# A change to a kernel

A Trainium2 kernel in raw Bass. Each change is traced through the code before it is run; then its result is given, and at the end why.

## The inputs

From the reference program:

~~~python
D_MODEL = 1024
BATCH = 1
SEQ = 1024
DEPTH = 1
DEC_BATCH = 8
DEC_SEQ = 16
PAST_LEN = 1024
CHUNK = 64
GMLP_CHUNK = 128
GMLP_WIDTH = D_MODEL // 2
GMLP_HEADS = 4
GMLP_HEAD_DIM = GMLP_WIDTH // GMLP_HEADS
SSM_WIDTH = D_MODEL - GMLP_WIDTH
SSM_GROUP = 16
SSM_GROUPS = SSM_WIDTH // SSM_GROUP
SSM_STATE = 64
MIX_WIDTH = GMLP_WIDTH + SSM_WIDTH
IN_WIDTH = 2 * GMLP_WIDTH + SSM_WIDTH
N_EXPERTS = 16
N_EXPERT_GROUPS = 4
EXPERTS_PER_GROUP = N_EXPERTS // N_EXPERT_GROUPS
TOP_K = 2
D_EXPERT = D_MODEL // 2
EPS = 1e-6
DT_MIN = 1e-3
DT_MAX = 1e-1
kernel_name = 'hybrid_gmlp_s5_moe_stream_step'
F32 = jnp.float32
~~~

The reference program's inputs, by name, type and shape:

~~~text
x_prompt: float32 [1, 1024, 1024]
x_sample: float32 [8, 16, 1024]
c_prompt: float32 [1, 1024]
c_sample: float32 [8, 1024]
state_s5_re: float32 [1, 8, 32, 64]
state_s5_im: float32 [1, 8, 32, 64]
w_ada: float32 [1, 1024, 6144]
b_ada: float32 [1, 6144]
g_norm_mix: float32 [1, 1024]
g_norm_ffn: float32 [1, 1024]
w_in: float32 [1, 1024, 1536]
gmlp_v_gain: float32 [1, 512]
gmlp_w_spatial: float32 [1, 4, 128, 128]
gmlp_b_spatial: float32 [1, 4, 128]
s5_a_re: float32 [1, 32, 64]
s5_a_im: float32 [1, 32, 64]
s5_log_dt: float32 [1, 32]
s5_b_re: float32 [1, 32, 64, 16]
s5_b_im: float32 [1, 32, 64, 16]
s5_c_re: float32 [1, 32, 16, 64]
s5_c_im: float32 [1, 32, 16, 64]
s5_d: float32 [1, 32, 16]
s5_w_glu: float32 [1, 512, 512]
s5_b_glu: float32 [1, 512]
w_out: float32 [1, 1024, 1024]
w_router: float32 [1024, 16]
b_router: float32 [16]
w_gate: float32 [1, 16, 1024, 512]
w_up: float32 [1, 16, 1024, 512]
w_down: float32 [1, 16, 512, 1024]
g_final: float32 [1024]
~~~

## The kernel

This version passes the check below. Parts that the changes do not touch are left out, as marked.

~~~python
import math
from contextlib import ExitStack
import concourse.bass as bass
from concourse import mybir
ALU = mybir.AluOpType
ACT = mybir.ActivationFunctionType
AX = mybir.AxisListType
F32 = mybir.dt.float32
I32 = mybir.dt.int32
BF16 = mybir.dt.bfloat16
F32R = mybir.dt.float32r
P = 128
D = 1024
KD = D // P
SEQ, DB, DS = 1024, 8, 16
NT = (SEQ + DB * DS) // P
TP = SEQ // P
TOK = NT * P
NC = 1 + DB
GW = D // 2
GH = 4
KG = GW // P
SG, SQ, SS = 32, 16, 64
PR = SG // 2
L = 8
CH = TOK // L
CP = SEQ // L
SB = 2
NE, NG, EG = 16, 4, 4
DE = D // 2
KE = DE // P
BN = 192
HB = BN // 2
CAP = TOK
ROUNDS = CAP // BN
EXTRA = 2 * TOK // (BN + 1)
MAXB = NE + EXTRA
LROWS = (MAXB + 1) * BN
SLOTS, SLW = 2 * KE + KE, D
EPS = 1e-6
PI = math.pi
TWO_PI_HI = 6.28125
TWO_PI_MID = 0.0019340515136718750
TWO_PI_LO = 2 * math.pi - TWO_PI_HI - TWO_PI_MID
assert CAP % BN == 0 and L * SQ == P
def hybrid_step(nc, x_prompt, x_sample, c_prompt, c_sample, state_re, state_im, w_ada, b_ada, g_mix, g_ffn,
# ... lines 47 to 50 left out
    with ctx:
        def sb(name, shape, dt=F32):
            return ctx.enter_context(nc.sbuf_tensor(name, shape, dt))
        def sem(name):
            return ctx.enter_context(nc.semaphore(name))
        ctx.enter_context(nc.allow_non_contiguous_dma(reason="small parameter tables"))
        ub_d = nc.dram_tensor("ub_scratch", (GW, L, CH), F32).ap()
        y_d = nc.dram_tensor("y_scratch", (GW, L, CH), F32).ap()
        h2_d = nc.dram_tensor("h2_scratch", (TOK, D), F32).ap()
        list_d = nc.dram_tensor("list_scratch", (LROWS, 1), I32).ap()
        ys_d = nc.dram_tensor("expert_rows", (MAXB * BN, D), F32).ap()
# ... lines 62 to 69 left out
        def area(region, start, *shape, parts=P):
            n = math.prod(shape)
            a = off[region] + start
            flat = arena[0:parts, a:a + n]
            if len(shape) == 1:
                return flat
            names = ["i", "j", "k", "l"][:len(shape)]
            return flat.rearrange("p (" + " ".join(names) + ") -> p " + " ".join(names),
                                  **dict(zip(names[1:], shape[1:])))
        ring = area("RW", 0, 3, KD, 512)
        hT = area("RA", 0, KD, TOK)
        H = area("RA", 0, 2, PR, CH)
        Y = area("RA", 4608, SG, CH)
        dtmp = area("RC", 0, SG, SQ)
        uT = area("RB", 0, KG, TOK)
        vn = area("RC", 0, NT, GW)
        bT = area("RC", 0, KG, TOK)
        ubT = area("RD", 0, 2, L, CH)
        U = area("RE", 0, SG, CH)
        yT = area("RE", 0, KG, L * CH)
        W = area("RF", 0, 2, PR, L + 1, SQ)
        X1 = area("RE", 0, NT, D)
        MT = area("RG", 0, SG, P)
# ... lines 93 to 96 left out
        crow = area("RB", 768, 4, P)
        wsrow = area("RB", 1280, GH, P)
        junk_x = area("RB", 2304, 512).bitcast(BF16)
        junk_h = area("RA", 5120, 512).bitcast(BF16)
        zi = area("RB", 2816, LROWS // P).bitcast(I32)
        zf = area("RT", 2048, 512)
        vgain = area("RD", 1536, GW)
        bsp = area("RD", 512, GH, P)
        smp = area("RT", 1024, 6, PR, DB)
        cc = area("RT", 2048, 2, PR, SQ)
        arows = area("RD", 1024, 512, parts=NC)
        EH = area("RT", 512, 2, PR, SS)
# ... lines 109 to 112 left out
        KT = area("RE", 0, SG, P, parts=SQ)
# ... lines 114 to 117 left out
        gfb = area("RD", 0, 2, D)
# ... lines 119 to 125 left out
        XR = area("RB", 0, 2, D, parts=HB)
        OUT = area("RB", 2048, 2, D, parts=HB)
# ... lines 128 to 131 left out
        def rounded(name, region, start, *shape, dt=F32R):
            return nc.alloc_sbuf_tensor_at(name, [P, *shape], dt, offset=arena_at + 4 * (off[region] + start))
# ... lines 134 to 136 left out
                for n in range(SLOTS)]
        x_hl = rounded("x_hl", "RC", 0, KD, 2, BN)
        he_hl = rounded("he_hl", "RT", 0, 2, KE, HB + P)
        SLICE_ORDER = [("gate", 0), ("up", 0), ("gate", 1), ("up", 1), ("gate", 2), ("up", 2), ("gate", 3), ("up", 3)] \
            + [("down", f) for f in range(KE)]
        YA = area("RW", 0, 4, 2, D)
        fin = area("RW", 8192, 2, D)
        gfin = area("RG", 0, D)
        rt = area("RC", 0, 16, NT * NE)
        ident = sb("ident", [P, P])
        tri = sb("tri", [P, P], BF16)
        ones = sb("ones", [P, P], BF16)
        modT = sb("modT", [P, 48, NC])
# ... lines 150 to 154 left out
        LP = sb("LP", [P, 2, PR, L + 1])
        LR = sb("LR", [P, 2, PR, L])
# ... lines 157 to 181 left out
        B = [ctx.enter_context(nc.psum_tensor(f"bank{i}", [P, 512], F32)) for i in range(8)]
        names = ("ys_zero idx_seen wide_in ws_zero ld_gain ld_vec ld_s5 ld_c ld_mlp ld_x0 ld_x1 ld_x2 ld_x3 ld_w0 ld_w1 ld_w2 ld_xres ld_gates "
                 "consts zeroed cols_t cond_t s5_t ws_t cond_done cT_done w_table kt_ps kt_sb kt_done mt_placed "
                 "ada_rows ada_ps ada_sb am_done sq_done x_rs x_norm x_used xt_ps ht_sb_v ht_sb_s ring_used ub_ps ub_sb ub_out0 ub_out1 u_in "
                 "v_ps v_gelu v_done v_out uu_ps u_sb e_done g_nat g_ps g_sb v5_ps v5_used h_done ws_done "
                 "mix_ps mix_sb y_ps y_sb y_out y_in glu_ps sig_sb b_done bc_ps bc_sb wo_ps wo_used x1_done ss_done rs_done "
                 "h2_rows h2_out0 h2_out1 h2t_ps h2t_sb lg_ps exp_done e_in oh_done pre_ps pos_done list_zero scat tab_done "
                 "idx_in rows_in xt2_ps xt2_sb gate_done up_done he_full silu_done he_done w_used hi_done lo_done xh_done down_ps out_sb out_d rows_free "
                 "comb_in0 comb_in1 comb_in2 comb_in3 comb_used comb_scaled fin_ss fin_rs fin_done y_done0 y_done1 fs_t fs_sb fs_out chain_v chain_s chain_g chain_p smp wdiag "
                 "x_scale e_out dt_in mg_in ang_in cs_in stats_v std_v ldq mod_all").split()
        S = {n: sem(n) for n in names}
        LDS = [sem(f"ld_slice{n}") for n in range(SLOTS)]
        block = ctx.enter_context(nc.Block())
        def chained(eng, s):
            count = [0]
            def link(ins):
                count[0] += 1
                ins.then_inc(s, 1)
                eng.wait_ge(s, count[0])
            return link
        def cols(w, c):
            return w.rearrange("(k p) n -> p k n", p=P)[:, :, c * 512:(c + 1) * 512]
        ORDER = [("ada", c) for c in range(4)] + [("in", 2), ("in", 1), ("in", 0)] \
            + [("ada", c) for c in range(4, 12)] + [("glu", 0), ("out", 0), ("out", 1)]
        WSRC = {"ada": w_ada[0], "in": w_in[0], "glu": w_glu[0], "out": w_out[0]}
        place = {item: n for n, item in enumerate(ORDER)}
        LDW = [S["ld_w0"], S["ld_w1"], S["ld_w2"]]
        def arrived(eng, item):
            n = place[item]
            eng.wait_ge(LDW[n % 3], 16 * (n // 3 + 1))
            return ring[:, n % 3]
        def ada_bank(c):
            return B[(4 if c < 4 else 0) + c % 2]
        x_rows = x_prompt[0].rearrange("(t p) d -> t p d", p=P)
        xs_rows = x_sample.rearrange("b s d -> (b s) d")
        def x_tile(t):
            return x_rows[t] if t < TP else xs_rows
        def c_rows(eng, r, c_in):
            for h in range(2):
                for gg in range(8):
                    src = c_in[0, 16 * h + 2 * gg:16 * h + 2 * gg + 2].rearrange("a q p -> q a p")
                    eng.dma_start(crow[16 * gg:16 * gg + 16, 2 * r + h].rearrange("q (a p) -> q a p", a=2), src).then_inc(S["ld_c"], 16)
        @block.sync
        def _(sp):
            sp.dma_start(rows[0:8, 0], c_prompt.rearrange("a (k p) -> (a k) p", p=P)).then_inc(S["ld_vec"], 16)
            sp.dma_start(rows[8:72, 0], c_sample.rearrange("a (k p) -> (a k) p", p=P)).then_inc(S["ld_vec"], 16)
            sp.dma_start(rows[0:48, 1], b_ada.rearrange("a (k p) -> (a k) p", p=P)).then_inc(S["ld_vec"], 16)
            sp.dma_start(rows[48:56, 1], g_mix.rearrange("a (k p) -> (a k) p", p=P)).then_inc(S["ld_vec"], 16)
            sp.dma_start(rows[56:64, 1], g_ffn.rearrange("a (k p) -> (a k) p", p=P)).then_inc(S["ld_vec"], 16)
            sp.dma_start(rows[64:68, 1], b_glu.rearrange("a (k p) -> (a k) p", p=P)).then_inc(S["ld_vec"], 16)
            for n in range(3):
                kind, c = ORDER[n]
                sp.dma_start(ring[:, n], cols(WSRC[kind], c)).then_inc(LDW[n], 16)
            for n in range(3, len(ORDER)):
                kind, c = ORDER[n]
                sp.wait_ge(S["ring_used"], n - 2)
                dst = ring[:, n % 3, 0:4] if kind == "glu" else ring[:, n % 3]
                sp.dma_start(dst, cols(WSRC[kind], c)).then_inc(LDW[n % 3], 16)
            def slices(e, used):
                for n, (kind, f) in enumerate(SLICE_ORDER):
                    if used is not None:
                        sp.wait_ge(S["w_used"], used + n + 1)
                    if kind == "down":
                        sp.dma_start(w_raw[n], w_down[0, e].rearrange("a (f p) n -> p (a f) n", p=P)[:, f]).then_inc(LDS[n], 16)
                    else:
                        w = w_gate if kind == "gate" else w_up
                        src = w[0, e].rearrange("a (k p) n -> p (a k) n", p=P)[:, :, P * f:P * f + P]
                        sp.dma_start(w_raw[n].rearrange("p (k n) -> p k n", k=KD), src).then_inc(LDS[n], 16)
            sp.wait_ge(S["ring_used"], len(ORDER))
            slices(slice(0, 1), None)
            sp.wait_ge(S["tab_done"], 1)
            n_blocks = sp.value_load(nblk[0:1, 0:1], min_val=NE, max_val=NE + EXTRA)
            with sp.Fori(1, n_blocks) as i:
                e = sp.value_load(tab[0:1, bass.ds(i, 1)], min_val=0, max_val=NE - 1)
                slices(bass.ds(e, 1), SLOTS * (i - 1))
            for t in range(NT):
                sp.wait_ge(S["fin_done"], t + 1)
                dst = y_prompt[0].rearrange("(t p) d -> t p d", p=P)[t] if t < TP else y_sample.rearrange("b s d -> (b s) d")
                sp.dma_start(dst, fin[:, t % 2]).then_inc(S[f"y_done{t % 2}"], 16)
            sp.wait_ge(S["y_done0"], 16 * 5)
            sp.wait_ge(S["y_done1"], 16 * 4)
            sp.wait_ge(S["fs_out"], 64)
            sp.wait_ge(S["v_out"], 16)
        @block.gpsimd
        def _(gp):
# ... lines 267 to 320 left out
            gp.wait_ge(S["h_done"], 1)
            gp.wait_ge(S["ld_xres"], 32)
            lk(g.memset(zf, 0.0))
            gp.dma_start(ys_d[NE * BN:MAXB * BN].rearrange("(p a) (b n) -> p (a b) n", p=64, n=512),
                         zf[0:64].unsqueeze(1).to_broadcast([64, EXTRA * BN // 64 * 2, 512])).then_inc(S["ys_zero"], 16)
            gp.wait_ge(S["list_zero"], 16)
            gp.wait_ge(S["pos_done"], 1)
            for t in range(NT):
                for k in range(2):
                    gp.indirect_dma_start(out=list_d, out_offset=bass.IndirectOffsetOnAxis(ap=lst[:, k, t:t + 1], axis=0),
                                          in_=tokid[:, t:t + 1], in_offset=None).then_inc(S["scat"], 16)
            gp.wait_ge(S["scat"], 16 * 2 * NT)
            gp.wait_ge(S["h2_out0"], 16 * 5)
            gp.wait_ge(S["h2_out1"], 16 * 4)
# ... lines 335 to 358 left out
        def _(act):
# ... lines 360 to 364 left out
            def x_sumsq(t):
                act.wait_ge(S[f"ld_x{t % 4}"], 16 * (t // 4 + 1))
                lk(a.activation(junk_x, xin[t % 4], ACT.Square, accum_out=st[:, 0, t:t + 1]))
                a.activation(st[:, 1, t:t + 1], st[:, 0, t:t + 1], ACT.Sqrt, scale=1.0 / D, bias=eps[:, 0:1]).then_inc(S["sq_done"], 1)
            def modulation_rows(c):
                act.wait_ge(S["ring_used"], place["ada", c] + 1)
                if c:
                    act.wait_ge(S["ada_ps"], c)
                a.copy(arows, ada_bank(c)[0:NC, :]).then_inc(S["ada_rows"], 1)
# ... lines 374 to 394 left out
            for t in range(NT):
# ... lines 396 to 400 left out
                        last = a.activation(hT[:, k, P * t:P * t + P], B[2 * (t % 2) + k // 4][:, P * (k % 4):P * (k % 4) + P],
                                            ACT.Identity, scale=Am[:, k, 0:1], bias=modT[:, k, 0:1])
                    last.then_inc(S["ht_sb_s"], 1)
                if 1 <= t and t + 3 < NT:
                    x_sumsq(t + 3)
            act.wait_ge(S["ld_s5"], 16 * 8)
            a.activation(q[:, 1], q[:, 0], ACT.Exp).then_inc(S["dt_in"], 1)
            act.wait_ge(S["mg_in"], 1)
# ... lines 409 to 464 left out
            for n in range(6):
                act.wait_ge(S["y_ps"], n + 1)
                m = min(3, PR - 3 * n)
                for o in range(2):
                    last = a.activation(Y[:, 6 * n + o:6 * n + 2 * m:2], B[4 + 2 * (n % 2) + o][:, 0:m * CH].rearrange("p (g c) -> p g c", g=m),
                                        ACT.Gelu_apprx_tanh)
                last.then_inc(S["y_sb"], 1)
            act.wait_ge(S["y_sb"], 6)
            for s in range(L):
                act.dma_start(y_d[:, s].rearrange("(g q) c -> q g c", q=SQ), Y[SQ * s:SQ * s + SQ]).then_inc(S["y_out"], 16)
            act.wait_ge(S["y_out"], 16 * L)
            act.dma_start(yT, y_d.rearrange("(j p) s c -> p j (s c)", p=P)).then_inc(S["y_in"], 16)
            act.wait_ge(S["fs_t"], 1)
            a.copy(fsr, B[2][:, :].rearrange("p (r m) -> p r m", r=4)).then_inc(S["fs_sb"], 1)
            act.wait_ge(S["fs_sb"], 1)
            for r, (o_p, o_s) in enumerate(((sp_re, ss_re), (sp_im, ss_im))):
                act.dma_start(o_s[0].rearrange("b (g a) p -> (b g) (a p)", a=2), fsr[:, r]).then_inc(S["fs_out"], 16)
                act.dma_start(o_p[0, 0].rearrange("(g a) p -> g (a p)", a=2), fsr[0:PR, 2 + r]).then_inc(S["fs_out"], 16)
            act.wait_ge(S["v_done"], 1)
            act.dma_start(v_new[0].rearrange("b s d -> (b s) d"), vn[:, NT - 1]).then_inc(S["v_out"], 16)
            act.wait_ge(S["mix_ps"], NT)
            act.wait_ge(S["mod_all"], 1)
            def widen(dst, src, first):
                a.copy(dst.rearrange("p (k b s) -> p k b s", k=KD, b=DB),
                       src[:, first:first + KD, 1:NC].unsqueeze(3).to_broadcast([P, KD, DB, DS])).then_inc(S["wide_in"], 1)
            for n, (src, first) in ((1, (Af, 0)), (3, (modT, 24)), (5, (modT, 16))):
                widen(bc[:, n], src, first)
            for n in range(6):
                act.wait_ge(S["bc_ps"], n + 1)
                for h in range(2):
                    last = a.copy(bc[:, n, 512 * h:512 * h + 512], B[2 * (n % 2) + h][:, :])
                last.then_inc(S["bc_sb"], 1)
            for n in range(16):
                j = n // 4
                act.wait_ge(S["glu_ps"], n + 1)
                if n >= 2:
                    act.wait_ge(S["b_done"], n - 1)
                a.activation(ytm[:, n % 2], B[4 + n % 4][:, 0:288], ACT.Sigmoid, bias=vecT[:, 64 + j:65 + j]).then_inc(S["sig_sb"], 1)
            act.wait_ge(S["b_done"], 16)
            act.dma_start(X1[:, 0:TP], x_prompt[0].rearrange("(t p) d -> p t d", p=P)).then_inc(S["ld_xres"], 16)
            act.dma_start(X1[:, TP], xs_rows).then_inc(S["ld_xres"], 16)
            act.wait_ge(S["fs_out"], 64)
            widen(gfb[:, 1], modT, 40)
            for n in range(6, 8):
                act.wait_ge(S["bc_ps"], n + 1)
                for h in range(2):
                    last = a.copy(gfb[:, n - 6, 512 * h:512 * h + 512], B[2 * (n % 2) + h][:, :])
                last.then_inc(S["bc_sb"], 1)
            def h2_columns(t):
                act.wait_ge(S["h2t_ps"], t + 1)
                if t >= 2:
                    act.wait_ge(S["lg_ps"], t - 1)
                for h in range(2):
                    last = a.copy(h2T[:, t % 2, 4 * h:4 * h + 4], B[h][:, :].rearrange("p (k m) -> p k m", k=4))
                last.then_inc(S["h2t_sb"], 1)
                act.dma_start(h2_d[P * t:P * t + P], h2r[:, t % 2]).then_inc(S[f"h2_out{t % 2}"], 16)
            for t in range(NT):
                act.wait_ge(S["x1_done"], t + 1)
                lk(a.activation(junk_h, X1[:, t], ACT.Square, accum_out=st[:, 0, t:t + 1]))
                a.activation(st[:, 1, t:t + 1], st[:, 0, t:t + 1], ACT.Sqrt, scale=1.0 / D, bias=eps[:, 0:1]).then_inc(S["ss_done"], 1)
                if t:
                    h2_columns(t - 1)
            h2_columns(NT - 1)
            act.dma_start(gfin, g_final.partition_broadcast(P)).then_inc(S["ld_gates"], 16)
            act.wait_ge(S["e_in"], 1)
            a.activation(rt[:, 1], rt[:, 0], ACT.Exp).then_inc(S["exp_done"], 1)
            def high_parts(i, *slots):
                for n in slots:
                    act.wait_ge(LDS[n], 16 * i + 16)
                    a.copy(w_hi[n], w_raw[n]).then_inc(S["hi_done"], 1)
            act.wait_ge(S["h2_out0"], 16 * 5)
            act.wait_ge(S["h2_out1"], 16 * 4)
            high_parts(0, *range(8))
            act.wait_ge(S["tab_done"], 1)
            n_blocks = act.value_load(nblk[0:1, 0:1], min_val=NE, max_val=NE + EXTRA)
            last_block = act.value_load(nblk[0:1, 1:2], min_val=NE - 1, max_val=NE + EXTRA - 1)
            def rows_to_columns(i, h):
                act.wait_ge(S["xt2_ps"], 2 * i + h + 1)
                for m in range(2):
                    last = a.copy(x_hl[:, 4 * m:4 * m + 4, 0, HB * h:HB * h + HB],
                                  B[2 * h + m][:, 0:4 * HB].rearrange("p (k n) -> p k n", k=4))
                last.then_inc(S["xh_done"], 1)
# ... lines 547 to 569 left out
            def first_choice(t):
                act.wait_ge(S[f"comb_in{t % 4}"], 32 * (t // 4) + 32)
                a.activation(YA[:, t % 4, 0], YA[:, t % 4, 0], ACT.Copy, scale=gates[:, 0, t:t + 1]).then_inc(S["comb_scaled"], 1)
# ... lines 573 to 581 left out
        def _(pe):
            T = nc.tensor
# ... lines 584 to 591 left out
            def modulation(c):
                w = arrived(pe, ("ada", c))
                if c >= 2:
                    pe.wait_ge(S["ada_sb"], c - 1)
                for k in range(KD):
                    last = T.matmul(ada_bank(c)[0:NC, :], cT[:, :, k], w[:, k], start=(k == 0), stop=(k == KD - 1))
                last.then_inc(S["ring_used"], 1)
            def modulation_turned(c):
                pe.wait_ge(S["ada_rows"], c + 1)
                for j in range(4):
                    last = T.transpose(ada_bank(c)[:, NC * j:NC * j + NC], arows[:, P * j:P * j + P], ident[0:NC, 0:NC])
                last.then_inc(S["ada_ps"], 1)
            def turned(x, t, banks):
                for k in range(KD):
                    last = T.transpose(B[banks + k // 4][:, P * (k % 4):P * (k % 4) + P], x[:, P * k:P * k + P], ident[:, :])
                return last
            def x_turned(t):
                pe.wait_ge(S["x_norm"], t + 1)
                if t >= 2:
                    pe.wait_ge(S["ht_sb_v"], t - 1)
                    pe.wait_ge(S["ht_sb_s"], t - 1)
                turned(xin[t % 4], t, 2 * (t % 2)).then_inc(S["xt_ps"], 1)
            pe.wait_ge(S["cond_done"], 2)
            pe.wait_ge(S["ws_done"], 1)
            modulation(0)
            x_turned(0)
            modulation(1)
            modulation_turned(0)
            x_turned(1)
            modulation(2)
            modulation_turned(1)
            pe.wait_ge(S["ld_s5"], 16 * 8)
            pe.wait_ge(S["ld_c"], 16 * 32)
            for r in range(2):
                T.transpose(B[6][:, PR * r:PR * r + PR], arow[0:PR, r], ident[0:PR, 0:PR])
# ... lines 627 to 686 left out
            def g_turned(s):
                pe.wait_ge(S["g_nat"], s + 1)
                if s >= 2:
                    pe.wait_ge(S["g_sb"], s - 1)
                for r in range(2):
                    for i in range(SB):
                        last = T.transpose(B[2 + s % 2][:, P * (SB * r + i):P * (SB * r + i) + P],
                                           gnat[:, r, i].rearrange("p l q -> p (l q)"), ident[:, :])
                last.then_inc(S["g_ps"], 1)
# ... lines 696 to 712 left out
            def mix(t):
                if t >= 2:
                    pe.wait_ge(S["mix_sb"], t - 1)
                for h in range(GH):
                    last = T.matmul(B[t % 2][:, P * h:P * h + P], vn[:, t, P * h:P * h + P], (wT if t < TP else wS)[:, h],
                                    start=True, stop=True)
                last.then_inc(S["mix_ps"], 1)
# ... lines 720 to 745 left out
            last.then_inc(S["fs_t"], 1)
            pe.wait_ge(S["mix_sb"], NT)
            pe.wait_ge(S["mod_all"], 1)
            def spread(n, src, first, own):
                if n >= 2:
                    pe.wait_ge(S["bc_sb"], n - 1)
                if n % 2:
                    pe.wait_ge(S["wide_in"], n // 2 + 1)
                for k in range(KD):
                    col = src[:, first + k]
                    wide = col[:, 0:1].to_broadcast([P, P]) if n % 2 == 0 else own[:, P * k:P * k + P]
                    last = T.transpose(B[2 * (n % 2) + k // 4][:, P * (k % 4):P * (k % 4) + P], wide, ident[:, :])
                last.then_inc(S["bc_ps"], 1)
            pe.wait_ge(S["fs_sb"], 1)
            for n, (src, first) in enumerate(((Af, 0), (Af, 0), (modT, 24), (modT, 24), (modT, 16), (modT, 16))):
                spread(n, src, first, bc[:, n])
            w = arrived(pe, ("glu", 0))
            pe.wait_ge(S["y_sb"], 6)
            pe.wait_ge(S["y_in"], 16)
            for n in range(16):
# ... lines 766 to 772 left out
            pe.wait_ge(S["glu_ps"], 16)
            pe.sem_inc(S["ring_used"], 1)
            pe.wait_ge(S["bc_sb"], 6)
            w2 = [arrived(pe, ("out", 0)), arrived(pe, ("out", 1))]
            pe.wait_ge(S["b_done"], 16)
            pe.wait_ge(S["sig_sb"], 16)
            def h2_turn(t):
                pe.wait_ge(S["h2_rows"], t + 1)
                if t:
                    pe.wait_ge(S["h2t_sb"], t)
                turned(h2r[:, t % 2], t, 0).then_inc(S["h2t_ps"], 1)
            def router(t):
                pe.wait_ge(S["h2t_sb"], t + 1)
                for k in range(KD):
                    last = T.matmul(B[2][:, NE * t:NE * t + NE], h2T[:, t % 2, k], wr[:, k], start=(k == 0), stop=(k == KD - 1))
                last.then_inc(S["lg_ps"], 1)
            for t in range(NT):
                for h in range(2):
                    n = 2 * t + h
                    if n >= 4:
                        pe.wait_ge(S["wo_used"], n - 3)
                    for k in range(KD):
                        m = (uT if k < KG else bT)[:, k % KG, P * t:P * t + P]
                        last = T.matmul(B[4 + n % 4][:, :], m, w2[h][:, k], start=(k == 0), stop=(k == KD - 1))
                    last.then_inc(S["wo_ps"], 1)
                if t == 0:
                    for n in (6, 7):
                        spread(n, modT, 40, gfb[:, 1])
                    pe.wait_ge(S["bc_sb"], 8)
                if t >= 1:
                    h2_turn(t - 1)
                if t >= 2:
                    router(t - 2)
            pe.wait_ge(S["wo_ps"], 2 * NT)
            pe.sem_inc(S["ring_used"], 1)
            pe.sem_inc(S["ring_used"], 1)
            router(NT - 2)
            h2_turn(NT - 1)
            router(NT - 1)
            pe.wait_ge(S["consts"], 3)
            pe.wait_ge(S["oh_done"], 1)
            oh = ohb[:, :, :].rearrange("p t e -> p (t e)")
            T.matmul(B[3][:, 0:NT * NE], tri[:, :], oh, start=True, stop=False)
            for d in range(1, NT):
                T.matmul(B[3][:, NE * d:NT * NE], ones[:, :], oh[:, 0:(NT - d) * NE], start=False, stop=(d == NT - 1))
            for t in range(NT):
                last = T.matmul(B[2][:, 256:256 + NE], ones[:, :], oh[:, NE * t:NE * t + NE], start=(t == 0), stop=(t == NT - 1))
            last.then_inc(S["pre_ps"], 1)
            pe.wait_ge(S["tab_done"], 1)
            n_blocks = pe.value_load(nblk[0:1, 0:1], min_val=NE, max_val=NE + EXTRA)
            last_block = pe.value_load(nblk[0:1, 1:2], min_val=NE - 1, max_val=NE + EXTRA - 1)
            def turn_rows(i):
                pe.wait_ge(S["rows_in"], 32 * i + 32)
                for h in range(2):
                    for k in range(KD):
                        last = T.transpose(B[2 * h + k // 4][:, HB * (k % 4):HB * (k % 4) + HB], XR[:, h, P * k:P * k + P],
                                           ident[0:HB, 0:HB])
                    last.then_inc(S["xt2_ps"], 1)
# ... lines 831 to 833 left out
            def products(o, w_h, w_l, k, first, last):
                T.matmul(o[:, 0:2 * BN], w_h, x_hl[:, k].rearrange("p r n -> p (r n)"), start=first, stop=False)
                return T.matmul(o[:, 0:BN], w_l, x_hl[:, k, 0], start=False, stop=last)
# ... lines 837 to 872 left out
        def _(dve):
            v = nc.vector
            lk = chained(dve, S["chain_v"])
            def tt(o, a, b, op):
                return v.tensor_tensor(o, a, b, op)
            dve.wait_ge(S["ws_done"], 1)
            v.memset(wT[64:P, :, 0:64], 0.0).then_inc(S["ws_done"], 1)
            def cmul(o, x, y, t):
                lk(tt(t[0], x[0], y[0], ALU.mult))
                lk(tt(t[1], x[1], y[1], ALU.mult))
                lk(tt(o[0], t[0], t[1], ALU.subtract))
                lk(tt(t[0], x[0], y[1], ALU.mult))
                lk(tt(t[1], x[1], y[0], ALU.mult))
                lk(tt(o[1], t[0], t[1], ALU.add))
            def modulation(c):
                dve.wait_ge(S["ada_ps"], c + 1)
                tt(modT[:, 4 * c:4 * c + 4], ada_bank(c)[:, 0:4 * NC].rearrange("p (j c) -> p j c", j=4),
                   vecT[:, 4 * c:4 * c + 4].unsqueeze(2).to_broadcast([P, 4, NC]), ALU.add).then_inc(S["ada_sb"], 1)
            def x_normalised(t):
                dve.wait_ge(S["sq_done"], t + 1)
                lk(v.reciprocal(st[:, 4, t:t + 1], st[:, 1, t:t + 1]))
                v.tensor_scalar(xin[t % 4], xin[t % 4], st[:, 4, t:t + 1], None, ALU.mult).then_inc(S["x_norm"], 1)
# ... lines 895 to 904 left out
            for t in range(NT):
# ... lines 906 to 915 left out
                        lk(tt(o, src, Am[:, k, 1:NC].unsqueeze(2).to_broadcast([P, DB, DS]), ALU.mult))
                        last = tt(o, o, modT[:, k, 1:NC].unsqueeze(2).to_broadcast([P, DB, DS]), ALU.add)
                last.then_inc(S["ht_sb_v"], 1)
                if 1 <= t and t + 3 < NT:
                    x_normalised(t + 3)
            dve.wait_ge(S["cond_t"], 3)
            dve.wait_ge(S["dt_in"], 1)
            tt(q[:, 2], aT[:, 0], q[:, 1], ALU.mult).then_inc(S["mg_in"], 1)
# ... lines 924 to 929 left out
            def wrap(x):
                for op, lim, add in ((ALU.is_gt, PI, -2 * PI), (ALU.is_lt, -PI, 2 * PI)):
                    lk(v.tensor_scalar(q[:, 10], x, lim, add, op, ALU.mult))
                    lk(tt(x, x, q[:, 10], ALU.add))
# ... lines 934 to 957 left out
            def square(c, s, t0, t1):
                lk(tt(t0, c, c, ALU.mult))
                lk(tt(t1, s, s, ALU.mult))
                lk(v.scalar_tensor_tensor(out=s, in0=s, scalar=2.0, in1=c, op0=ALU.mult, op1=ALU.mult))
                lk(tt(c, t0, t1, ALU.subtract))
                lk(tt(t0, c, c, ALU.mult))
                lk(tt(t1, s, s, ALU.mult))
                lk(tt(t0, t0, t1, ALU.add))
                lk(v.tensor_scalar(t0, t0, -0.5, 1.5, ALU.mult, ALU.add))
                lk(tt(c, c, t0, ALU.mult))
                lk(tt(s, s, t0, ALU.mult))
# ... lines 969 to 1013 left out
            E = tuple(H[:, r, :, 0:P] for r in range(2))
# ... lines 1015 to 1082 left out
            for t in range(NT):
# ... lines 1084 to 1089 left out
                else:
                    for h in range(GH):
                        lk(tt(mtm[:, h].rearrange("p (b s) -> p b s", b=DB), src[:, P * h:P * h + P].rearrange("p (b s) -> p b s", b=DB),
                              bsp[:, h, 0:DS].unsqueeze(1).to_broadcast([P, DB, DS]), ALU.add))
                tt(uT[:, :, P * t:P * t + P], uT[:, :, P * t:P * t + P], mtm, ALU.mult).then_inc(S["mix_sb"], 1)
            dve.wait_ge(S["v_out"], 16)
            for n in range(16):
                j, tb = divmod(n, 4)
                dve.wait_ge(S["sig_sb"], n + 1)
                o = bT[:, j].rearrange("p (c s) -> p s c", s=L)[:, 2 * tb:2 * tb + 2]
                tt(o, ytm[:, n % 2].rearrange("p (s c) -> p s c", s=2),
                   yT[:, j, 288 * tb:288 * tb + 288].rearrange("p (s c) -> p s c", s=2), ALU.mult).then_inc(S["b_done"], 1)
            dve.wait_ge(S["ld_xres"], 32)
            dve.wait_ge(S["bc_sb"], 6)
            dve.wait_ge(S["y_out"], 16 * L)
            for t in range(NT):
                c = 0 if t < TP else 1
# ... lines 1107 to 1118 left out
                if t >= 2:
                    dve.wait_ge(S[f"h2_out{t % 2}"], 16 * (t // 2))
                    dve.wait_ge(S["h2t_ps"], t - 1)
                lk(v.scalar_tensor_tensor(out=h2r[:, t % 2], in0=X1[:, t], scalar=st[:, 4, t:t + 1], in1=bc[:, c],
                                          op0=ALU.mult, op1=ALU.mult))
                tt(h2r[:, t % 2], h2r[:, t % 2], bc[:, 2 + c], ALU.add).then_inc(S["h2_rows"], 1)
            dve.wait_ge(S["lg_ps"], NT)
            dve.wait_ge(S["v_out"], 16)
            r3 = [rt[:, n].rearrange("p (t e) -> p t e", e=NE) for n in range(16)]
            r4 = [rt[:, n].rearrange("p (g e) -> p g e", e=EG) for n in range(16)]
# ... lines 1129 to 1139 left out
            def rank(o, x, t, w):
                for i in range(4):
                    lk(v.memset(o[:, :, i], float(i)))
                for d in (1, 2, 3):
                    lk(tt(t[:, :, 0:4 - d], x[:, :, d:4], x[:, :, 0:4 - d], ALU.is_gt))
                    lk(tt(o[:, :, 0:4 - d], o[:, :, 0:4 - d], t[:, :, 0:4 - d], ALU.add))
                    lk(tt(o[:, :, d:4], o[:, :, d:4], t[:, :, 0:4 - d], ALU.subtract))
# ... lines 1147 to 1202 left out
            v.tensor_copy(nblk[:, :], shift[0:1, 0:2]).then_inc(S["tab_done"], 1)
# ... lines 1204 to 1209 left out
            def low_parts(i, *slots):
                for n in slots:
                    dve.wait_ge(S["hi_done"], SLOTS * i + n + 1)
                    tt(w_lo[n], w_raw[n], w_hi[n], ALU.subtract).then_inc(S["lo_done"], 1)
            def both_halves(o, bank):
                return v.tensor_reduce(o, bank[:, 0:2 * BN].rearrange("p (r n) -> p n r", r=2), AX.X, ALU.add)
            def columns_low(i, h):
                dve.wait_ge(S["xh_done"], 2 * i + h + 1)
                for m in range(2):
                    sl = slice(HB * h, HB * h + HB)
                    last = tt(x_hl[:, 4 * m:4 * m + 4, 1, sl], B[2 * h + m][:, 0:4 * HB].rearrange("p (k n) -> p k n", k=4),
                              x_hl[:, 4 * m:4 * m + 4, 0, sl], ALU.subtract)
                last.then_inc(S["xt2_sb"], 1)
            def block_on_dve(i, more):
                for f in range(KE):
                    here = (i, 8 + 2 * f) if f < 2 else (i + 1, 2 * f - 4)
                    split = f < 2 or more
                    dve.wait_ge(S["w_used"], SLOTS * i + 2 * f + 1)
                    both_halves(gate[:, f % 2], B[f % 2]).then_inc(S["gate_done"], 1)
                    if split:
                        low_parts(*here)
                    dve.wait_ge(S["w_used"], SLOTS * i + 2 * f + 2)
                    both_halves(up[:, f % 2], B[2 + f % 2]).then_inc(S["up_done"], 1)
                    dve.wait_ge(S["up_done"], KE * i + f + 1)
                    dve.wait_ge(S["silu_done"], KE * i + f + 1)
                    tt(he[:, f % 2], sil[:, f % 2], up[:, f % 2], ALU.mult).then_inc(S["he_full"], 1)
                    tt(he_hl[:, 0, f, 0:BN], sil[:, f % 2], up[:, f % 2], ALU.mult).then_inc(S["he_full"], 1)
                    dve.wait_ge(S["he_full"], 2 * (KE * i + f) + 2)
                    tt(he_hl[:, 1, f, 0:BN], he[:, f % 2], he_hl[:, 0, f, 0:BN], ALU.subtract).then_inc(S["he_done"], 1)
                    if split:
                        low_parts(here[0], here[1] + 1)
                if more:
                    low_parts(i + 1, 4)
                    columns_low(i + 1, 0)
                    columns_low(i + 1, 1)
                    low_parts(i + 1, 5, 6, 7)
                dve.wait_ge(S["out_d"], 32 * i + 16)
                for h in range(2):
                    for n in range(2):
                        if h == 1 and n == 1:
                            dve.wait_ge(S["w_used"], SLOTS * i + SLOTS)
                        else:
                            dve.wait_ge(S["down_ps"], 3 * i + 2 * h + n + 1)
                        last = v.tensor_copy(OUT[:, h, 512 * n:512 * n + 512], B[4 + 2 * h + n][0:HB, :])
                    last.then_inc(S["out_sb"], 1)
# ... lines 1255 to 1260 left out
                block_on_dve(i, True)
            block_on_dve(last_block, False)
            dve.wait_ge(S["ld_gates"], 16)
            def combined(t):
                dve.wait_ge(S["comb_scaled"], t + 1)
                y0, y1 = YA[:, t % 4, 0], YA[:, t % 4, 1]
                lk(v.scalar_tensor_tensor(out=y0, in0=y1, scalar=gates[:, 1, t:t + 1], in1=y0, op0=ALU.mult, op1=ALU.add))
                lk(tt(y0, y0, gfb[:, 0 if t < TP else 1], ALU.mult))
                tt(X1[:, t], X1[:, t], y0, ALU.add).then_inc(S["fin_ss"], 1)
# ... lines 1270 to 1281 left out
_INS = ['x_prompt', 'x_sample', 'c_prompt', 'c_sample', 'state_s5_re', 'state_s5_im', 'w_ada', 'b_ada', 'g_norm_mix',
# ... lines 1283 to 1285 left out
_OUTS = [(1, SEQ, D), (DB, DS, D), (1, 1, SG, SS), (1, 1, SG, SS), (1, DB, SG, SS), (1, DB, SG, SS), (1, DB, DS, GW)]
def kernel(**inputs):
# ... lines 1288 to 1293 left out
    for name in _INS:
        a = _np.ascontiguousarray(inputs[name])
        arrays[f"in_{name}_dram"] = a
        args.append(nc.dram_tensor(f"in_{name}_dram", a.shape, _mybir.dt.from_np(a.dtype), kind="ExternalInput").ap())
    for i, shape in enumerate(_OUTS):
        args.append(nc.dram_tensor(f"out_{i}_dram", shape, _mybir.dt.float32, kind="ExternalOutput").ap())
# ... lines 1300 to 1303 left out
~~~

## The check

Each version is built for the chip and then run in the instruction-level simulator with its race detector on. The run must end, and the outputs must be finite and agree with the reference within bounds. A version can fail by a data race, a semaphore race, a deadlock, NaN or inf, wrong values, a read of memory that it has not written, or a refusal by the build. The simulator fills memory that was never written with NaN and refuses most reads of bytes that still belong to an earlier tile.

## Change 1, to the kernel above

~~~diff
--- before.py
+++ after.py
@@ -97,9 +97,9 @@
         crow = area("RB", 768, 4, P)
         wsrow = area("RB", 1280, GH, P)
         junk_x = area("RB", 2304, 512).bitcast(BF16)
-        junk_h = area("RA", 5120, 512).bitcast(BF16)
+        junk_h = area("RT", 2048, 512).bitcast(BF16)
         zi = area("RB", 2816, LROWS // P).bitcast(I32)
-        zf = area("RT", 2048, 512)
+        zf = area("RD", 2048, 256)
         vgain = area("RD", 1536, GW)
         bsp = area("RD", 512, GH, P)
         smp = area("RT", 1024, 6, PR, DB)
@@ -137,6 +137,13 @@
                 for n in range(SLOTS)]
         x_hl = rounded("x_hl", "RC", 0, KD, 2, BN)
         he_hl = rounded("he_hl", "RT", 0, 2, KE, HB + P)
+        wo_raw = [rounded(f"wo_raw{h}", "RW", 4096 * (1 + h), KD, 512, dt=F32) for h in range(2)]
+        wo_lo = [rounded(f"wo_lo{h}", "RW", 4096 * (1 + h), KD, 512) for h in range(2)]
+        wo_hi = [rounded("wo_hi0", "RA", 5120, KD, 512), rounded("wo_hi1", "RW", 0, KD, 512)]
+        m_hi = rounded("m_hi", "RD", 0, 2, KD, P)
+        u_lo = rounded("u_lo", "RB", 0, KG, TOK)
+        b_lo = rounded("b_lo", "RC", 0, KG, TOK)
+        WO_PIECES = [(0, 0), (0, 2), (0, 4), (0, 6), (1, 4), (1, 6), (1, 0), (1, 2)]
         SLICE_ORDER = [("gate", 0), ("up", 0), ("gate", 1), ("up", 1), ("gate", 2), ("up", 2), ("gate", 3), ("up", 3)] \
             + [("down", f) for f in range(KE)]
         YA = area("RW", 0, 4, 2, D)
@@ -185,7 +192,7 @@
                  "ada_rows ada_ps ada_sb am_done sq_done x_rs x_norm x_used xt_ps ht_sb_v ht_sb_s ring_used ub_ps ub_sb ub_out0 ub_out1 u_in "
                  "v_ps v_gelu v_done v_out uu_ps u_sb e_done g_nat g_ps g_sb v5_ps v5_used h_done ws_done "
                  "mix_ps mix_sb y_ps y_sb y_out y_in glu_ps sig_sb b_done bc_ps bc_sb wo_ps wo_used x1_done ss_done rs_done "
-                 "h2_rows h2_out0 h2_out1 h2t_ps h2t_sb lg_ps exp_done e_in oh_done pre_ps pos_done list_zero scat tab_done "
+                 "h2_rows h2_out0 h2_out1 h2t_ps h2t_sb lg_ps exp_done e_in wo_hi_done wo_lo_done mh_done ml_done oh_done pre_ps pos_done list_zero scat tab_done "
                  "idx_in rows_in xt2_ps xt2_sb gate_done up_done he_full silu_done he_done w_used hi_done lo_done xh_done down_ps out_sb out_d rows_free "
                  "comb_in0 comb_in1 comb_in2 comb_in3 comb_used comb_scaled fin_ss fin_rs fin_done y_done0 y_done1 fs_t fs_sb fs_out chain_v chain_s chain_g chain_p smp wdiag "
                  "x_scale e_out dt_in mg_in ang_in cs_in stats_v std_v ldq mod_all").split()
@@ -206,6 +213,7 @@
         WSRC = {"ada": w_ada[0], "in": w_in[0], "glu": w_glu[0], "out": w_out[0]}
         place = {item: n for n, item in enumerate(ORDER)}
         LDW = [S["ld_w0"], S["ld_w1"], S["ld_w2"]]
+        assert [place[item] % 3 for item in (("glu", 0), ("out", 0), ("out", 1))] == [0, 1, 2]
         def arrived(eng, item):
             n = place[item]
             eng.wait_ge(LDW[n % 3], 16 * (n // 3 + 1))
@@ -221,6 +229,8 @@
                 for gg in range(8):
                     src = c_in[0, 16 * h + 2 * gg:16 * h + 2 * gg + 2].rearrange("a q p -> q a p")
                     eng.dma_start(crow[16 * gg:16 * gg + 16, 2 * r + h].rearrange("q (a p) -> q a p", a=2), src).then_inc(S["ld_c"], 16)
+        def y_store(eng, pos):
+            eng.dma_start(y_d[:, pos].rearrange("(g q) c -> q g c", q=SQ), Y[SQ * pos:SQ * pos + SQ]).then_inc(S["y_out"], 16)
         @block.sync
         def _(sp):
             sp.dma_start(rows[0:8, 0], c_prompt.rearrange("a (k p) -> (a k) p", p=P)).then_inc(S["ld_vec"], 16)
@@ -235,8 +245,13 @@
             for n in range(3, len(ORDER)):
                 kind, c = ORDER[n]
                 sp.wait_ge(S["ring_used"], n - 2)
-                dst = ring[:, n % 3, 0:4] if kind == "glu" else ring[:, n % 3]
+                dst = {"glu": ring[:, n % 3, 0:4], "out": wo_raw[c % 2][:, :, :]}.get(kind, ring[:, n % 3])
                 sp.dma_start(dst, cols(WSRC[kind], c)).then_inc(LDW[n % 3], 16)
+            sp.wait_ge(S["y_sb"], 6)
+            for pos in range(L // 2):
+                y_store(sp, pos)
+            sp.wait_ge(S["y_out"], 16 * L)
+            sp.dma_start(yT, y_d.rearrange("(j p) s c -> p j (s c)", p=P)).then_inc(S["y_in"], 16)
             def slices(e, used):
                 for n, (kind, f) in enumerate(SLICE_ORDER):
                     if used is not None:
@@ -321,8 +336,8 @@
             gp.wait_ge(S["h_done"], 1)
             gp.wait_ge(S["ld_xres"], 32)
             lk(g.memset(zf, 0.0))
-            gp.dma_start(ys_d[NE * BN:MAXB * BN].rearrange("(p a) (b n) -> p (a b) n", p=64, n=512),
-                         zf[0:64].unsqueeze(1).to_broadcast([64, EXTRA * BN // 64 * 2, 512])).then_inc(S["ys_zero"], 16)
+            gp.dma_start(ys_d[NE * BN:MAXB * BN].rearrange("(p a) (b n) -> p (a b) n", p=64, n=256),
+                         zf[0:64].unsqueeze(1).to_broadcast([64, EXTRA * BN // 64 * 4, 256])).then_inc(S["ys_zero"], 16)
             gp.wait_ge(S["list_zero"], 16)
             gp.wait_ge(S["pos_done"], 1)
             for t in range(NT):
@@ -401,8 +416,8 @@
                         last = a.activation(hT[:, k, P * t:P * t + P], B[2 * (t % 2) + k // 4][:, P * (k % 4):P * (k % 4) + P],
                                             ACT.Identity, scale=Am[:, k, 0:1], bias=modT[:, k, 0:1])
                     last.then_inc(S["ht_sb_s"], 1)
-                if 1 <= t and t + 3 < NT:
-                    x_sumsq(t + 3)
+                if 2 <= t and t + 2 < NT:
+                    x_sumsq(t + 2)
             act.wait_ge(S["ld_s5"], 16 * 8)
             a.activation(q[:, 1], q[:, 0], ACT.Exp).then_inc(S["dt_in"], 1)
             act.wait_ge(S["mg_in"], 1)
@@ -470,10 +485,8 @@
                                         ACT.Gelu_apprx_tanh)
                 last.then_inc(S["y_sb"], 1)
             act.wait_ge(S["y_sb"], 6)
-            for s in range(L):
-                act.dma_start(y_d[:, s].rearrange("(g q) c -> q g c", q=SQ), Y[SQ * s:SQ * s + SQ]).then_inc(S["y_out"], 16)
-            act.wait_ge(S["y_out"], 16 * L)
-            act.dma_start(yT, y_d.rearrange("(j p) s c -> p j (s c)", p=P)).then_inc(S["y_in"], 16)
+            for pos in range(L // 2, L):
+                y_store(act, pos)
             act.wait_ge(S["fs_t"], 1)
             a.copy(fsr, B[2][:, :].rearrange("p (r m) -> p r m", r=4)).then_inc(S["fs_sb"], 1)
             act.wait_ge(S["fs_sb"], 1)
@@ -494,22 +507,34 @@
                 for h in range(2):
                     last = a.copy(bc[:, n, 512 * h:512 * h + 512], B[2 * (n % 2) + h][:, :])
                 last.then_inc(S["bc_sb"], 1)
+            def wo_high(piece):
+                h, k = WO_PIECES[piece]
+                a.copy(wo_hi[h][:, k:k + 2], wo_raw[h][:, k:k + 2]).then_inc(S["wo_hi_done"], 1)
+            def m_high(t):
+                if t >= 2:
+                    act.wait_ge(S["wo_ps"], 2 * t - 2)
+                a.copy(m_hi[:, t % 2, 0:KG], uT[:, :, P * t:P * t + P])
+                a.copy(m_hi[:, t % 2, KG:KD], bT[:, :, P * t:P * t + P]).then_inc(S["mh_done"], 1)
             for n in range(16):
                 j = n // 4
                 act.wait_ge(S["glu_ps"], n + 1)
                 if n >= 2:
                     act.wait_ge(S["b_done"], n - 1)
                 a.activation(ytm[:, n % 2], B[4 + n % 4][:, 0:288], ACT.Sigmoid, bias=vecT[:, 64 + j:65 + j]).then_inc(S["sig_sb"], 1)
+                if n == 4:
+                    act.wait_ge(S["y_out"], 16 * L)
+                    for h in range(2):
+                        arrived(act, ("out", h))
+                if 4 <= n < 10:
+                    wo_high(n - 4)
+            act.wait_ge(S["fs_out"], 64)
             act.wait_ge(S["b_done"], 16)
+            m_high(0)
+            wo_high(6)
+            wo_high(7)
+            m_high(1)
             act.dma_start(X1[:, 0:TP], x_prompt[0].rearrange("(t p) d -> p t d", p=P)).then_inc(S["ld_xres"], 16)
             act.dma_start(X1[:, TP], xs_rows).then_inc(S["ld_xres"], 16)
-            act.wait_ge(S["fs_out"], 64)
-            widen(gfb[:, 1], modT, 40)
-            for n in range(6, 8):
-                act.wait_ge(S["bc_ps"], n + 1)
-                for h in range(2):
-                    last = a.copy(gfb[:, n - 6, 512 * h:512 * h + 512], B[2 * (n % 2) + h][:, :])
-                last.then_inc(S["bc_sb"], 1)
             def h2_columns(t):
                 act.wait_ge(S["h2t_ps"], t + 1)
                 if t >= 2:
@@ -524,10 +549,19 @@
                 a.activation(st[:, 1, t:t + 1], st[:, 0, t:t + 1], ACT.Sqrt, scale=1.0 / D, bias=eps[:, 0:1]).then_inc(S["ss_done"], 1)
                 if t:
                     h2_columns(t - 1)
+                if t + 2 < NT:
+                    m_high(t + 2)
             h2_columns(NT - 1)
+            act.wait_ge(S["wo_ps"], 2 * NT)
+            widen(gfb[:, 1], modT, 40)
             act.dma_start(gfin, g_final.partition_broadcast(P)).then_inc(S["ld_gates"], 16)
             act.wait_ge(S["e_in"], 1)
             a.activation(rt[:, 1], rt[:, 0], ACT.Exp).then_inc(S["exp_done"], 1)
+            for n in range(6, 8):
+                act.wait_ge(S["bc_ps"], n + 1)
+                for h in range(2):
+                    last = a.copy(gfb[:, n - 6, 512 * h:512 * h + 512], B[4 + 2 * (n % 2) + h][:, :])
+                last.then_inc(S["bc_sb"], 1)
             def high_parts(i, *slots):
                 for n in slots:
                     act.wait_ge(LDS[n], 16 * i + 16)
@@ -614,12 +648,12 @@
             pe.wait_ge(S["cond_done"], 2)
             pe.wait_ge(S["ws_done"], 1)
             modulation(0)
-            x_turned(0)
             modulation(1)
             modulation_turned(0)
-            x_turned(1)
+            x_turned(0)
             modulation(2)
             modulation_turned(1)
+            x_turned(1)
             pe.wait_ge(S["ld_s5"], 16 * 8)
             pe.wait_ge(S["ld_c"], 16 * 32)
             for r in range(2):
@@ -746,15 +780,15 @@
             last.then_inc(S["fs_t"], 1)
             pe.wait_ge(S["mix_sb"], NT)
             pe.wait_ge(S["mod_all"], 1)
-            def spread(n, src, first, own):
+            def spread(n, src, first, own, banks=0):
                 if n >= 2:
-                    pe.wait_ge(S["bc_sb"], n - 1)
+                    pe.wait_ge(S["bc_sb"], min(n - 1, 6))
                 if n % 2:
                     pe.wait_ge(S["wide_in"], n // 2 + 1)
                 for k in range(KD):
                     col = src[:, first + k]
                     wide = col[:, 0:1].to_broadcast([P, P]) if n % 2 == 0 else own[:, P * k:P * k + P]
-                    last = T.transpose(B[2 * (n % 2) + k // 4][:, P * (k % 4):P * (k % 4) + P], wide, ident[:, :])
+                    last = T.transpose(B[banks + 2 * (n % 2) + k // 4][:, P * (k % 4):P * (k % 4) + P], wide, ident[:, :])
                 last.then_inc(S["bc_ps"], 1)
             pe.wait_ge(S["fs_sb"], 1)
             for n, (src, first) in enumerate(((Af, 0), (Af, 0), (modT, 24), (modT, 24), (modT, 16), (modT, 16))):
@@ -773,8 +807,6 @@
             pe.wait_ge(S["glu_ps"], 16)
             pe.sem_inc(S["ring_used"], 1)
             pe.wait_ge(S["bc_sb"], 6)
-            w2 = [arrived(pe, ("out", 0)), arrived(pe, ("out", 1))]
-            pe.wait_ge(S["b_done"], 16)
             pe.wait_ge(S["sig_sb"], 16)
             def h2_turn(t):
                 pe.wait_ge(S["h2_rows"], t + 1)
@@ -791,14 +823,16 @@
                     n = 2 * t + h
                     if n >= 4:
                         pe.wait_ge(S["wo_used"], n - 3)
+                    pe.wait_ge(S["ml_done"], t + 1)
+                    if t == 0:
+                        pe.wait_ge(S["wo_lo_done"], 4 + 4 * h)
+                    o = B[4 + n % 4][:, :]
                     for k in range(KD):
-                        m = (uT if k < KG else bT)[:, k % KG, P * t:P * t + P]
-                        last = T.matmul(B[4 + n % 4][:, :], m, w2[h][:, k], start=(k == 0), stop=(k == KD - 1))
+                        m_h, m_l = m_hi[:, t % 2, k], (u_lo if k < KG else b_lo)[:, k % KG, P * t:P * t + P]
+                        T.matmul(o, m_h, wo_hi[h][:, k], start=(k == 0), stop=False)
+                        T.matmul(o, m_h, wo_lo[h][:, k], start=False, stop=False)
+                        last = T.matmul(o, m_l, wo_hi[h][:, k], start=False, stop=(k == KD - 1))
                     last.then_inc(S["wo_ps"], 1)
-                if t == 0:
-                    for n in (6, 7):
-                        spread(n, modT, 40, gfb[:, 1])
-                    pe.wait_ge(S["bc_sb"], 8)
                 if t >= 1:
                     h2_turn(t - 1)
                 if t >= 2:
@@ -809,6 +843,9 @@
             router(NT - 2)
             h2_turn(NT - 1)
             router(NT - 1)
+            pe.wait_ge(S["wo_used"], 2 * NT)
+            for n in (6, 7):
+                spread(n, modT, 40, gfb[:, 1], banks=4)
             pe.wait_ge(S["consts"], 3)
             pe.wait_ge(S["oh_done"], 1)
             oh = ohb[:, :, :].rearrange("p t e -> p (t e)")
@@ -818,6 +855,7 @@
             for t in range(NT):
                 last = T.matmul(B[2][:, 256:256 + NE], ones[:, :], oh[:, NE * t:NE * t + NE], start=(t == 0), stop=(t == NT - 1))
             last.then_inc(S["pre_ps"], 1)
+            pe.wait_ge(S["bc_sb"], 8)
             pe.wait_ge(S["tab_done"], 1)
             n_blocks = pe.value_load(nblk[0:1, 0:1], min_val=NE, max_val=NE + EXTRA)
             last_block = pe.value_load(nblk[0:1, 1:2], min_val=NE - 1, max_val=NE + EXTRA - 1)
@@ -916,8 +954,8 @@
                         lk(tt(o, src, Am[:, k, 1:NC].unsqueeze(2).to_broadcast([P, DB, DS]), ALU.mult))
                         last = tt(o, o, modT[:, k, 1:NC].unsqueeze(2).to_broadcast([P, DB, DS]), ALU.add)
                 last.then_inc(S["ht_sb_v"], 1)
-                if 1 <= t and t + 3 < NT:
-                    x_normalised(t + 3)
+                if 2 <= t and t + 2 < NT:
+                    x_normalised(t + 2)
             dve.wait_ge(S["cond_t"], 3)
             dve.wait_ge(S["dt_in"], 1)
             tt(q[:, 2], aT[:, 0], q[:, 1], ALU.mult).then_inc(S["mg_in"], 1)
@@ -1092,6 +1130,15 @@
                         lk(tt(mtm[:, h].rearrange("p (b s) -> p b s", b=DB), src[:, P * h:P * h + P].rearrange("p (b s) -> p b s", b=DB),
                               bsp[:, h, 0:DS].unsqueeze(1).to_broadcast([P, DB, DS]), ALU.add))
                 tt(uT[:, :, P * t:P * t + P], uT[:, :, P * t:P * t + P], mtm, ALU.mult).then_inc(S["mix_sb"], 1)
+            def wo_low(piece):
+                h, k = WO_PIECES[piece]
+                dve.wait_ge(S["wo_hi_done"], piece + 1)
+                tt(wo_lo[h][:, k:k + 2], wo_raw[h][:, k:k + 2], wo_hi[h][:, k:k + 2], ALU.subtract).then_inc(S["wo_lo_done"], 1)
+            def m_low(t):
+                dve.wait_ge(S["mh_done"], t + 1)
+                sl = slice(P * t, P * t + P)
+                tt(u_lo[:, :, sl], uT[:, :, sl], m_hi[:, t % 2, 0:KG], ALU.subtract)
+                tt(b_lo[:, :, sl], bT[:, :, sl], m_hi[:, t % 2, KG:KD], ALU.subtract).then_inc(S["ml_done"], 1)
             dve.wait_ge(S["v_out"], 16)
             for n in range(16):
                 j, tb = divmod(n, 4)
@@ -1099,6 +1146,12 @@
                 o = bT[:, j].rearrange("p (c s) -> p s c", s=L)[:, 2 * tb:2 * tb + 2]
                 tt(o, ytm[:, n % 2].rearrange("p (s c) -> p s c", s=2),
                    yT[:, j, 288 * tb:288 * tb + 288].rearrange("p (s c) -> p s c", s=2), ALU.mult).then_inc(S["b_done"], 1)
+                if 4 <= n < 10:
+                    wo_low(n - 4)
+            m_low(0)
+            wo_low(6)
+            wo_low(7)
+            m_low(1)
             dve.wait_ge(S["ld_xres"], 32)
             dve.wait_ge(S["bc_sb"], 6)
             dve.wait_ge(S["y_out"], 16 * L)
@@ -1122,6 +1175,8 @@
                 lk(v.scalar_tensor_tensor(out=h2r[:, t % 2], in0=X1[:, t], scalar=st[:, 4, t:t + 1], in1=bc[:, c],
                                           op0=ALU.mult, op1=ALU.mult))
                 tt(h2r[:, t % 2], h2r[:, t % 2], bc[:, 2 + c], ALU.add).then_inc(S["h2_rows"], 1)
+                if t + 2 < NT:
+                    m_low(t + 2)
             dve.wait_ge(S["lg_ps"], NT)
             dve.wait_ge(S["v_out"], 16)
             r3 = [rt[:, n].rearrange("p (t e) -> p t e", e=NE) for n in range(16)]
@@ -1261,6 +1316,7 @@
                 block_on_dve(i, True)
             block_on_dve(last_block, False)
             dve.wait_ge(S["ld_gates"], 16)
+            dve.wait_ge(S["bc_sb"], 8)
             def combined(t):
                 dve.wait_ge(S["comb_scaled"], t + 1)
                 y0, y1 = YA[:, t % 4, 0], YA[:, t % 4, 1]
~~~

### Trace

1. Hunks in order.
- Areas: `junk_h` RA 5120 to RT 2048; `zf` RT 2048 (512) to RD 2048 (256).
- New aliases: `wo_raw`/`wo_lo` RW 4096 and 8192; `wo_hi` RA 5120 and RW 0; `m_hi` RD 0; `u_lo` RB 0; `b_lo` RC 0.
- Semaphores `wo_hi_done wo_lo_done mh_done ml_done`; an assert on ring places; helper `y_store`.
- sp: "out" weights land in `wo_raw`; four y stores and the `yT` load move here.
- gp: `ys_zero` source reshaped to 256 columns.
- act: `x_sumsq` lookahead 3 to 2; four y stores; `wo_high`, `m_high`; `fs_out` wait moved up; gfb widen and copies moved late, to banks 4-7.
- pe: `x_turned` moved after `modulation_turned`; `spread` gains `banks`; waits on `out` and `b_done` removed; three-product output matmul; late spread; wait `bc_sb` 8.
- dve: lookahead, `wo_low`, `m_low`, final `bc_sb` 8.

2. Ring places. ORDER has 4+3+8+3 = 18 items; glu is 15, out0 16, out1 17, so slots 0, 1, 2 and the assert holds. `wo_raw[h]` at RW 4096 and 8192 is exactly slots 1 and 2. Load 16 waits `ring_used` 14 (item 13, slot 1) and load 17 waits 15 (item 14, slot 2). Previous readers are finished in both cases.

3. Does `wo_hi[1]` at RW 0 destroy glu weights? Glu fills `ring[:, 0, 0:4]`, words 0-2047. Pieces 4 and 5 are (1,4) and (1,6), words 2048-4095, whose last user was item 12; `arrived(act, ("out", 1))` implies `ring_used` 15. Pieces 6 and 7 write the glu half only after `act.wait_ge(S["b_done"], 16)`, which follows all glu products.

4. Does `wo_hi[0]` overwrite Y? RA 5120..9216 lies over Y (4608..9216). At n == 4 act waits `S["y_out"], 16 * L`: eight DMAs, four per queue, 128 in all, so only full completion meets it. The Trainium skill warns that intermediate DMA counts prove nothing; every wait on `y_out` here is for the full total. Other late tenants of RA are in omitted lines and cannot be listed.

5. Can sp stall? The stores come after load 17, which needs `ring_used` 15, that is all ada products. pe passes `mod_all` before glu, and glu alone waits for `y_in`. sp then waits `y_sb` 6 and `y_out` 128; act issues its half without waiting on sp. `yT` is written after all y stores, hence after all `y_ps` work on U. No cycle.

6. In-place splits. `wo_low` reads raw and hi and writes the same bytes as raw, behind `wo_hi_done` piece+1; act's read of that piece is finished. `m_low(t)` subtracts in place over uT and bT behind `mh_done` t+1. Two copies precede one increment in `m_high`, but the skill gives ScalarE as strict FIFO, and the increment on the second instruction is the completion that is awaited; bT and uT are read only after `b_done` 16, which dve issues after every mix write. Index slices `P*t` never meet another tile.

7. `m_hi` reuse. `m_high(t)`, t ≥ 2, waits `wo_ps` 2t-2, the end of tile t-2: t=2 waits 2, t=8 waits 14. That tile waited `ml_done` t-1, so dve's read is covered as well. Bytes RD 0..2048 also held bsp (512..1024), arows (1024) and vgain (1536). dve's reads of bsp end before `b_done`; `fs_out` 64 is now awaited before `m_high(0)`, which keeps any staging of fsr safe.

8. Glu-loop interleave. act at n=4 emits sigmoid 4, then piece 0; dve at n=4 emits `b_done` 5, then `wo_low(0)`, waiting `wo_hi_done` 1. act n=5 needs `b_done` 4. At n=9: piece 5 against `wo_hi_done` 6. Afterwards both run tile 0, pieces 6, 7, tile 1 in the same order. No circular wait.

9. Output loop. pe tile 0 needs `ml_done` 1, `wo_lo_done` 4 (pieces 0-3, all h=0) and 8 for h=1. Tile 2 needs `ml_done` 3, from dve iteration 0, which needs `mh_done` 3 from act iteration 0, which needs `wo_ps` 2 and `x1_done` 1: tile 0 only. A middle trip, t=4: act needs `h2t_ps` 4 (pe iteration 4, after `h2_rows` 4) and `wo_ps` 10 (pe tile 4); pe tile 4 needed `ml_done` 5 from dve iteration 2. Last production is at t=6, giving tile 8. It advances. Lines inside the dve loop are left out, but `x1_done` is per tile and pe may run one tile ahead.

10. Removed pe waits. `arrived` for out0/out1 is replaced by act's `arrived`, then `wo_hi_done`, then `wo_lo_done`; `b_done` 16 is implied by `ml_done`. `sig_sb` 16 stays for banks 4-7.

11. Operands. Stationary [128,128] and moving [128,512] F32R give 512 fp32 columns, one bank. Start is only on the first of 24 matmuls and stop only on the last. Hi·hi + hi·lo + lo·hi drops only lo·lo, the same scheme as `products`. All matmul operands are outputs of engine writes into F32R. Are values accurate enough? The dropped term is second order; routing could shift only on near ties.

12. gfb. `widen(gfb[:, 1])` follows `wo_ps` 18, so m_hi is dead. pe spreads after `wo_used` 18: n=6 writes banks 4, 5 and n=7 banks 6, 7; act reads `4 + 2*(n%2) + h`, the same. n=7 waits `wide_in` 4, which is three earlier widens plus this one. act takes Exp before `bc_ps`; Exp needs only `e_in`, which needs the routers that precede the spread. pe waits `bc_sb` 8 before blocks reuse banks 4-7, and `combined` waits 8 as well.

13. `zf`. 2112 rows over 64 partitions give 33 rows, times 4 pieces of 256 = 132, equal to 11*192//64*4. RD 2048..2304 lies beyond m_hi and gfb and inside ubT's 2304 words, so the bytes exist; ubT is long consumed when `ld_xres` 32 passes. Descriptors double to about 528 data per engine.

14. `junk_h`, RT 2048..2560, overlaps EH and cc. The old `zf` wrote there after `ld_xres`; `junk_h` is written after `x1_done`, which dve reaches after `ld_xres` 32. `zf` no longer lives there, so no DMA reads it.

15. Lookahead. Old t=1..5 gave tiles 4..8; new t=2..6 gives 4..8. `x_turned(4)` needs `x_norm` 5, from iteration 2. Moving `x_turned(0)` after `modulation_turned(0)` delays only `xt_ps`; its printed consumers also need Am from later ada chunks. The act and dve preludes are left out.

16. Forecast: no fault stands on the printed lines. The riskiest new access is act writing `wo_hi[0]` over Y during glu, closed by `act.wait_ge(S["y_out"], 16 * L)`. Remaining doubt is omitted tenants of RA above 5120 and of RD above 2048. The expected result is a pass.

Verdict before the run: it passes the check (chance of passing: 77 in 100).

### Result

The version passed the check.

## Why change 1 passed

A near version read memory that it had not written, or went out of bounds:

~~~text
RuntimeError: Attempt to read data for sbuf tensor u_raw_94 (id: 52) accessed memory that's potentially conflicting with
  - arena (line 53, 
~~~

From that version to this one:

~~~diff
--- before.py
+++ after.py
@@ -142,6 +142,6 @@
         wo_hi = [rounded("wo_hi0", "RA", 5120, KD, 512), rounded("wo_hi1", "RW", 0, KD, 512)]
         m_hi = rounded("m_hi", "RD", 0, 2, KD, P)
-        u_raw, u_lo = rounded("u_raw", "RB", 0, KG, TOK, dt=F32), rounded("u_lo", "RB", 0, KG, TOK)
-        b_raw, b_lo = rounded("b_raw", "RC", 0, KG, TOK, dt=F32), rounded("b_lo", "RC", 0, KG, TOK)
+        u_lo = rounded("u_lo", "RB", 0, KG, TOK)
+        b_lo = rounded("b_lo", "RC", 0, KG, TOK)
         WO_PIECES = [(0, 0), (0, 2), (0, 4), (0, 6), (1, 4), (1, 6), (1, 0), (1, 2)]
         SLICE_ORDER = [("gate", 0), ("up", 0), ("gate", 1), ("up", 1), ("gate", 2), ("up", 2), ("gate", 3), ("up", 3)] \
@@ -514,6 +514,6 @@
                 if t >= 2:
                     act.wait_ge(S["wo_ps"], 2 * t - 2)
-                a.copy(m_hi[:, t % 2, 0:KG], u_raw[:, :, P * t:P * t + P])
-                a.copy(m_hi[:, t % 2, KG:KD], b_raw[:, :, P * t:P * t + P]).then_inc(S["mh_done"], 1)
+                a.copy(m_hi[:, t % 2, 0:KG], uT[:, :, P * t:P * t + P])
+                a.copy(m_hi[:, t % 2, KG:KD], bT[:, :, P * t:P * t + P]).then_inc(S["mh_done"], 1)
             for n in range(16):
                 j = n // 4
@@ -1138,6 +1138,6 @@
                 dve.wait_ge(S["mh_done"], t + 1)
                 sl = slice(P * t, P * t + P)
-                tt(u_lo[:, :, sl], u_raw[:, :, sl], m_hi[:, t % 2, 0:KG], ALU.subtract)
-                tt(b_lo[:, :, sl], b_raw[:, :, sl], m_hi[:, t % 2, KG:KD], ALU.subtract).then_inc(S["ml_done"], 1)
+                tt(u_lo[:, :, sl], uT[:, :, sl], m_hi[:, t % 2, 0:KG], ALU.subtract)
+                tt(b_lo[:, :, sl], bT[:, :, sl], m_hi[:, t % 2, KG:KD], ALU.subtract).then_inc(S["ml_done"], 1)
             dve.wait_ge(S["v_out"], 16)
             for n in range(16):
~~~

Two risks decide this. The first is bookkeeping by tensor name. `uT` and `bT` are views cut from `arena`, and the mixing and gating steps write through them. Near version: `a.copy(m_hi[:, t % 2, 0:KG], u_raw[:, :, P * t:P * t + P])` read the same bytes as `u_raw`, a separate tensor that nothing printed writes. The message names `u_raw_94` as the tensor read and `arena` as the conflict; the reader is likely act's `m_high(0)`, the first such read. The rule comes from the check and the message, not a skill page: in the simulator, most reads of bytes must go through the tensor that last wrote them.

The passing version reads `uT` and `bT` in both `m_high` and `m_low`. `u_lo` and `b_lo` take over one tile's columns only when `m_low` writes them, and pe reads them under those names. `wo_raw` stays legal because its DMA writes through `wo_raw`.

The second risk is time. `wo_hi[0]` covers RA 5120 to 9216, inside `Y`, and `act.wait_ge(S["y_out"], 16 * L)` keeps that write behind all eight stores.

The near version's addresses held the intended values, so harm on a chip is doubtful; not run.

The trace in hindsight. The `Y` overlap (step 4) and the in-place split (step 6) were rightly chosen, but no step asked under which tensor name the split's inputs were written, which decided the near version. Step 6 is false in "bT and uT are read only after `b_done` 16": the mix line `tt(uT[:, :, P * t:P * t + P], uT[:, :, P * t:P * t + P], mtm, ALU.mult)` reads `uT` earlier, on dve; only the new reads follow `b_done` 16. Other counts hold on recount: 24 matmuls, 132 pieces, 528 descriptors, RA 5120 to 9216. Step 7 on `fsr`, and steps 4 and 15, rested on left-out lines. The pass settles, for the simulator, the doubt about other tenants of RA and RD.

To carry over. When a change lays new tensors over an arena, check for every read that the same tensor name, not merely the same address, last wrote those bytes, and that the earlier tenants' accesses are proved finished: where they are unordered DMAs on one semaphore, as on `y_out`, for instance by a wait for the full semaphore total.
